# A change to a kernel

A Trainium2 kernel in Tile for eight cores. Each change is traced through the code before it is run; then its result is given, and at the end why.

## The inputs

From the reference program:

~~~python
D_MODEL = 2048
BATCH = 1
SEQ = 256
DEPTH = 1
HEAD_DIM = 128
D_MIX = D_MODEL
RET_WIDTH = D_MIX // 2
FOX_WIDTH = D_MIX - RET_WIDTH
RET_HEADS = RET_WIDTH // HEAD_DIM
FOX_HEADS = FOX_WIDTH // HEAD_DIM
RET_CHUNK = 128
FOX_BLOCK = 128
ROPE_BASE = 10000.0
N_GROUPS = 4
EXPERTS_PER_GROUP = 8
N_EXPERTS = N_GROUPS * EXPERTS_PER_GROUP
TOP_K_FINE = 2
D_EXPERT = D_MODEL // 4
N_MOD = 6
EPS = 1e-6
IN_COLS = 4 * RET_WIDTH + 3 * FOX_WIDTH + FOX_HEADS
kernel_name = "hybrid_retention_fox_hmoe_layer"
_drawn_inputs = setup_float32
def setup_float32(seed: int = 0) -> dict:
    key = jax.random.key(0)
    ks = jax.random.split(key, 24)
    f32 = jnp.float32
    dm = D_MODEL
    nrm = lambda k, shape, sc: jax.random.normal(k, shape, f32) * sc
    gain = lambda k, shape: 1.0 + 0.02 * jax.random.normal(k, shape, f32)
    w_in_main = nrm(ks[2], (DEPTH, dm, IN_COLS - FOX_HEADS), dm ** -0.5)
    w_in_forget = nrm(ks[3], (DEPTH, dm, FOX_HEADS), 0.1 * dm ** -0.5)
    return {
        "x": jax.random.normal(ks[0], (BATCH, SEQ, dm), f32),
        "c": jax.random.normal(ks[1], (BATCH, dm), f32),
        "ada_w": nrm(ks[4], (DEPTH, dm, N_MOD * dm), 0.5 * dm ** -0.5),
        "ada_b": nrm(ks[5], (DEPTH, N_MOD * dm), 0.01),
        "norm_pre_mix": gain(ks[6], (DEPTH, dm)),
        "norm_post_mix": gain(ks[7], (DEPTH, dm)),
        "w_in": jnp.concatenate([w_in_main, w_in_forget], axis=-1),
        "fox_f_bias": 2.0 + 4.0 * jax.random.uniform(ks[8], (DEPTH, FOX_HEADS), f32),
        "ret_gn_w": gain(ks[9], (DEPTH, RET_WIDTH)),
        "fox_qn_w": gain(ks[10], (DEPTH, HEAD_DIM)),
        "fox_kn_w": gain(ks[11], (DEPTH, HEAD_DIM)),
        "fox_on_w": gain(ks[12], (DEPTH, FOX_WIDTH)),
        "w_out": nrm(ks[13], (DEPTH, D_MIX, dm), D_MIX ** -0.5),
        "norm_pre_ffn": gain(ks[14], (DEPTH, dm)),
        "norm_post_ffn": gain(ks[15], (DEPTH, dm)),
        "router_coarse_w": nrm(ks[16], (DEPTH, dm, N_GROUPS), dm ** -0.5),
        "router_coarse_b": nrm(ks[17], (DEPTH, N_GROUPS), 0.01),
        "router_fine_w": nrm(ks[18], (DEPTH, dm, N_EXPERTS), dm ** -0.5),
        "router_fine_b": nrm(ks[19], (DEPTH, N_EXPERTS), 0.01),
        "w1": nrm(ks[20], (DEPTH, N_EXPERTS, dm, D_EXPERT), dm ** -0.5),
        "w3": nrm(ks[21], (DEPTH, N_EXPERTS, dm, D_EXPERT), dm ** -0.5),
        "w2": nrm(ks[22], (DEPTH, N_EXPERTS, D_EXPERT, dm), D_EXPERT ** -0.5),
    }
def setup_float32(seed=0):
    import zlib
    import numpy as np
    out = dict(_drawn_inputs(seed))
    spreads = {}
    factors = {'norm_post_ffn': 8.0, 'router_fine_b': 2.976}
    for name, (base, spread) in spreads.items():
        noise = np.random.default_rng([zlib.crc32(name.encode()), seed]).standard_normal(out[name].shape)
        drawn = base * np.exp(spread * noise) if base else spread * noise
        out[name] = __import__('jax').numpy.asarray(drawn.astype(out[name].dtype))
    for name, factor in factors.items():
        out[name] = (out[name] * factor).astype(out[name].dtype)
    return out
def setup_inputs():
    return {k: jnp.asarray(v).astype(jnp.bfloat16) for k, v in setup_float32(0).items()}
~~~

## The kernel

This version passes the check below. Parts that the changes do not touch are left out, as marked.

~~~python
import numpy as np
import concourse.bass as bass
from concourse import mybir
BF = mybir.dt.bfloat16
F32 = mybir.dt.float32
ALU = mybir.AluOpType
ACT = mybir.ActivationFunctionType
AX = mybir.AxisListType
GROUP = [list(range(8))]
D = 2048
KT = 16
CAP = 64
EPS = 1e-6
BIG = 1e30
IN_FLIGHT = 4
UNITS = 14
def input_shard_spec():
    r = ("core_a", "core_b", "hbm")
    return {"w1": (None, r, None, None), "w3": (None, r, None, None), "w2": (None, r, None, None)}
def const_tables():
    p = np.arange(128)
    inv = 10000.0 ** (-np.arange(0, 128, 2, dtype=np.float64) / 128)
    pos = (np.arange(2)[None, :] * 128 + p[:, None]).astype(np.float64)
    ang = (pos[:, :, None] * inv[None, None, :]).astype(np.float64)
    cos, sin = np.cos(ang), np.sin(ang)
    main = np.concatenate([cos.reshape(128, 128), sin.reshape(128, 128)], axis=1).astype(np.float32)
    h = np.arange(8, dtype=np.float64)
    lg = np.log1p(-np.exp2(-5.0 - h))
    dec = np.stack([lg, np.full(8, -0.5 * np.log(128.0))], axis=1)
    return main, dec.astype(np.float32)
def kernel(tc, ins, outs):
# ... lines 32 to 35 left out
    V, S, P, T = nc.vector, nc.scalar, nc.gpsimd, nc.tensor
# ... lines 37 to 42 left out
    def wdma(out, in_, depth=IN_FLIGHT):
        i = nc.sync.dma_start(out=out, in_=in_)
        if len(hist) >= depth:
            tc.add_manual_dep(
                i.ins, hist[-depth].ins.name,
                mybir.DependencyInfo(mybir.DependencyClass.Sync, mybir.DependencyReason.DATA),
                reason="pace",
            )
        hist.append(i)
        return i
# ... lines 53 to 61 left out
    ):
        def acc(shape, dt=F32):
            return pa.tile(shape, dt, tag="acc", name="acc")
        def ps(shape, dt=F32):
            return pb.tile(shape, dt, tag="ps", name="ps")
        def unit(name):
            return wp.tile([128, 4096], BF, tag="wu", name=name)
        const = keep.tile([128, 256], F32, name="const")
        cos = const[:, 0:128].rearrange("p (j d) -> p j d", j=2)
        sin = const[:, 128:256].rearrange("p (j d) -> p j d", j=2)
        wide = keep.tile([128, 384], F32, name="wide")
        ident, strict, fold = (wide[:, 128 * i:128 * i + 128] for i in range(3))
        small = keep.tile([128, 512], BF, name="small")
        identb = small[:, 0:128]
# ... lines 76 to 78 left out
        onesb = keep.tile([128, 128], BF, name="onesb")
        onesf = keep.tile([128, 128], F32, name="onesf")
        epst = keep.tile([128, 1], F32, name="epst")
# ... lines 82 to 86 left out
        P.affine_select(out=identb, in_=onesb[:], **eye)
        P.affine_select(out=ident, in_=onesf[:], **eye)
        vecs = keep.tile([44, 128], BF, name="vecs")
        vecs2 = keep.tile([40, 128], BF, name="vecs2")
        vT = keep.tile([128, 84], F32, name="vT")
        rbias = keep.tile([128, 36], BF, name="rbias")
        wr = keep.tile([128, 2, 36], BF, name="wr")
        wz = keep.tile([128, KT], BF, name="wz")
        wzs = keep.tile([128, 2, 8], BF, name="wzs")
        x_nat = keep.tile([128, 2, D], BF, name="x_nat")
        ssx = keep.tile([128, 2], F32, name="ssx")
        xof = keep.tile([128, 2, 256], F32, name="xof")
        decay = keep.tile([128, 256], F32, name="decay")
        lgam = keep.tile([128, 2], F32, name="lgam")
        fbias = keep.tile([128, 1], BF, name="fbias")
        pA = [acc([128, 512]) for _ in range(2)]
        pB = [acc([128, 385]) for _ in range(2)]
        mods = [keep.tile([128, 20], F32, name="mod_s1"), keep.tile([128, 8], F32, name="mod_s2")]
        mall = [keep.tile([128, 8, 20], F32, name="mod_a1"), keep.tile([128, 8, 8], F32, name="mod_a2")]
        cact = keep.tile([128, 16], F32, name="cact")
        cs = keep.tile([128, 16, 2], BF, name="cs")
        def rsqrt(out, in_, n, parts=128):
            S.activation(out, in_, ACT.Ln, bias=epst[0:parts, :], scale=1.0 / n)
            S.activation(out, out, ACT.Exp, scale=-0.5)
        def sigmoid(out, in_):
            V.tensor_scalar(out, in_, -40.0, None, ALU.max)
            S.activation(out, out, ACT.Exp, scale=-1.0)
            S.activation(out, out, ACT.Ln, bias=1.0)
            S.activation(out, out, ACT.Exp, scale=-1.0)
        rte = tc.sbuf_pool(name="rt", bufs=1)
        rt = rte.__enter__()
        sb = [rt.tile([128, 8, 128], F32, name="sb0")]
        rec = [rt.tile([128, 8, 128], F32, name=f"rec{j}") for j in range(2)]
        with tc.sbuf_pool(name="ph1", bufs=1) as ph1:
            xT = ph1.tile([128, KT, 256], BF, name="xT")
            def rows(name):
                return ins[name][0].rearrange("(k p) -> k p", p=128)
# ... lines 124 to 133 left out
            P.tensor_copy(strictb, strict)
            P.iota(small[:, 384:448], pattern=[[1, 64]], base=0, channel_multiplier=0, allow_small_or_imprecise_dtypes=True)
            P.iota(decay[:], pattern=[[1, 256]], base=0, channel_multiplier=-1, allow_small_or_imprecise_dtypes=True)
            P.affine_select(out=decay[:], in_=decay[:], pattern=[[1, 256]], compare_op=ALU.is_ge, fill=1e6, base=0,
                            channel_multiplier=-1)
            mod_ = keep.tile([128, 48], F32, name="mod_")
            V.tensor_reduce(mod_[:, 0:32], ident.rearrange("p (a b) -> p b a", b=32), AX.X, ALU.add)
            V.tensor_reduce(mod_[:, 32:48], ident.rearrange("p (a b) -> p b a", b=16), AX.X, ALU.add)
            V.tensor_copy(fold.rearrange("p (a b) -> p a b", b=32), mod_[:, 0:32].unsqueeze(1).to_broadcast([128, 4, 32]))
            V.memset(pick, 0.0)
            for j in range(2):
# ... lines 145 to 147 left out
            def load_x():
                for j in range(2):
                    for q in range(2):
                        wdma(x_nat[:, j, q * 1024:(q + 1) * 1024],
                             x2[j * 128:(j + 1) * 128, q * 1024:(q + 1) * 1024])
            def load_small():
# ... lines 154 to 165 left out
                ld(out=vecs2[39:40, :], in_=rows("fox_kn_w"))
                ld(out=lgam[:], in_=dec_d[own].to_broadcast([128, 2]))
                ld(out=fbias[:], in_=ins["fox_f_bias"][0:1, own].to_broadcast([128, 1]))
                ld(out=rbias[:, 0:4], in_=ins["router_coarse_b"][0:1, :].to_broadcast([128, 4]))
                ld(out=rbias[:, 4:36], in_=ins["router_fine_b"][0:1, :].to_broadcast([128, 32]))
                for name, a, b in (("router_coarse_w", 0, 4), ("router_fine_w", 4, 36)):
                    ld(out=wr[:, :, a:b], in_=ins[name][0].rearrange("(r d p) c -> r p d c", r=8, d=2)[own].rearrange(
                        "o p d c -> (o p) d c"))
            ada_u = [None] * 6
            def load_ada(m, parts=4):
                u = unit(f"ada{m}")
                uv = u[:].rearrange("p (k c) -> p k c", c=256)
                src = ada.rearrange("(k p) c -> p k c", p=128)
                n = KT // parts
                for q in range(parts):
                    wdma(uv[:, n * q:n * q + n, :], src[:, n * q:n * q + n, ds(pid_sp * 256 + m * D, 256)],
                         depth=IN_FLIGHT if parts == 4 else 3)
                    if parts == 2:
                        load_next()
                ada_u[m] = uv
# ... lines 186 to 191 left out
            def load_next():
                if small_loads:
                    o, i = small_loads.pop(0)
                    nc.sync.dma_start(out=o, in_=i)
# ... lines 196 to 219 left out
            def mod_part(m):
                pm = pmod[m] = ps([128, 2, 2])
                for j in range(2):
                    for k in range(KT):
                        T.matmul(pm[:, j, :], lhsT=ada_u[m][:, k, j * 128:(j + 1) * 128], rhs=cs[:, k, :],
                                 start=(k == 0), stop=(k == KT - 1))
                g, o = (0, 2 * m) if m < 2 else (1, 2 * m - 4)
                t = mods[g][:, o:o + 2]
                V.tensor_tensor(t, pm[:, :, 0], vT[:, 32 + 2 * m:34 + 2 * m], ALU.add)
                V.tensor_tensor(t, t, pm[:, :, 1], ALU.add)
# ... lines 230 to 236 left out
            rstd1 = ph1.tile([128, 256], F32, name="rstd1")
            sq = ph1.tile([128, KT, 256], BF, tag="s8a", name="sq")
            pq = ps([128, 256])
            for q in range(4):
                S.activation(sq[:, 4 * q:4 * q + 4, :], xT[:, 4 * q:4 * q + 4, :], ACT.Square)
            for k in range(KT):
                T.matmul(pq[:], lhsT=onesb[:], rhs=sq[:, k, :], start=(k == 0), stop=(k == KT - 1))
            rsqrt(rstd1[:], pq[:], D)
            mod_part(0)
# ... lines 246 to 251 left out
            for j in range(2):
                for k in range(KT):
                    T.matmul(psx[:, j:j + 1], lhsT=sq[:, k, j * 128:(j + 1) * 128], rhs=onesb[:, 0:1],
                             start=(k == 0), stop=(k == KT - 1))
            V.tensor_copy(ssx[:], psx[:])
            a1 = keep.tile([128, KT], F32, name="a1")
            sh1 = keep.tile([128, KT], F32, name="sh1")
            V.scalar_tensor_tensor(a1[:].rearrange("p (r j) -> p r j", j=2), mall[0][:, :, 2:4], 1.0,
                                   vT[:, 16:32].rearrange("p (r j) -> p r j", j=2), ALU.add, ALU.mult)
            V.tensor_copy(sh1[:].rearrange("p (r j) -> p r j", j=2), mall[0][:, :, 0:2])
            V.tensor_copy(wz[:].rearrange("p (r j) -> p r j", j=2).unsqueeze(3),
                          mall[0][:, :, 4:20].rearrange("p r (j c) -> p r j c", c=8)[:, :, :, ds(pid_v, 1)])
            for q in range(4):
                P.tensor_copy(win_u[q][:, :, 896], wz[:, 4 * q:4 * q + 4])
            hh = ph1.tile([128, KT, 256], BF, tag="s8a", name="hh")
            hl = ph1.tile([128, KT, 256], BF, tag="s8b", name="hl")
            tmp = [ph1.tile([128, 256], F32, name=f"tmp{i}") for i in range(3)]
            for k in range(KT):
                t = tmp[k % 3]
                V.scalar_tensor_tensor(t[:], xT[:, k, :], a1[:, k:k + 1], rstd1[:], ALU.mult, ALU.mult)
                S.activation(hh[:, k, :], t[:], ACT.Identity, bias=sh1[:, k:k + 1])
                V.scalar_tensor_tensor(hl[:, k, :], t[:], sh1[:, k:k + 1], hh[:, k, :], ALU.add, ALU.subtract)
            V.tensor_copy(xof[:], xT[:, ds(pid_v * 2, 2), :])
            sb.append(ph1.tile([128, 8, 128], F32, name="sb1"))
            for j in range(2):
                P.memset(sb[j][:], 0.0)
            logit = keep.tile([128, 2], F32, name="logit")
            a2a = tc.collective(replica_groups=GROUP, shared_outs=[r[:] for r in rec], sems=2)
            ca = a2a.__enter__()
            vret, gate, rqk, r1, r2, fqk, vfox, sqj, ss, y, fbf = (
                rt.tile(shape, F32, name=name, tag=name) for name, shape in (
                    ("vret", [128, 2, 128]), ("gate", [128, 2, 128]), ("rqk", [128, 2, 256]), ("r1", [128, 2, 256]),
                    ("r2", [128, 2, 256]), ("fqk", [128, 2, 256]), ("vfox", [128, 2, 128]), ("sqj", [128, 128]),
                    ("ss", [128, 4]), ("y", [128, 2]), ("fbf", [128, 1])))
            def section(i, j, pid):
                return rec[j][:, ds((pid + i + 1) // 8 + i, 1), :].rearrange("p o f -> p (o f)")
            def prepare(j):
# ... lines 289 to 291 left out
                rsqrt(sj, sj, 128)
                c2 = cos[:, j, :].unsqueeze(1).to_broadcast([128, 2, 64])
                r2v = r2[:, j, :].rearrange("p (a h d) -> p a h d", a=2, h=2)
                rv = rqk[:, j, :].rearrange("p (a h d) -> p a h d", a=2, h=2)
                r1v = r1[:, j, :].rearrange("p (a h d) -> p a h d", a=2, h=2)
                for a in range(2):
                    av = section(a, j, pid_v).rearrange("p (h d) -> p h d", h=2)
# ... lines 299 to 303 left out
                for i in range(2):
                    V.tensor_scalar(fqk[:, j, i * 128:(i + 1) * 128], section(4 + i, j, pid_v), sj[:, i:i + 1],
                                    None, ALU.mult)
                S.copy(vret[:, j, :], section(2, j, pid_act))
                S.copy(vfox[:, j, :], section(6, j, pid_act))
            def open_gate(j):
                sigmoid(gate[:, j, :], section(3, j, pid_v))
                V.tensor_tensor(gate[:, j, :], gate[:, j, :], section(3, j, pid_v), ALU.mult)
            def copies(j, blocks):
                for i in blocks:
                    src = pA[j][:, 128 * i:128 * i + 128] if i < 4 else pB[j][:, 128 * i - 512:128 * i - 384]
                    V.tensor_copy(sb[j][:, ds((pid_v * 7 + i) % 8, 1), :].rearrange("p o f -> p (o f)"), src)
# ... lines 316 to 318 left out
            qkT = rt.tile([128, 4, 256], F32, name="qkT", tag="qkT")
            kns = rt.tile([128, 1], F32, name="kns", tag="kns")
            def turn(i, j):
                pt = ps([128, 128])
                src = (rqk, fqk)[i // 2]
                T.transpose(pt[:], src[:, j, (i % 2) * 128:(i % 2) * 128 + 128], ident)
                js = slice(j * 128, (j + 1) * 128)
                if i < 2:
                    V.tensor_copy(qkT[:, i, js], pt[:])
                else:
                    S.activation(qkT[:, i, js], pt[:], ACT.Identity, scale=vT[:, 82:83] if i == 2 else kns[:])
            groups = ((pA, 0, 512), (pB, 512, 897))
            for j in range(2):
                js = slice(j * 128, (j + 1) * 128)
                for gs in ((groups,) if j == 0 else ((groups[0],), (groups[1],))):
                    if gs == (groups[0],):
                        V.tensor_copy(fbf[:], fbias[:])
                        S.activation(decay[:], decay[:], ACT.Exp, scale=lgam[:, 0:1], bias=lgam[:, 1:2])
                        prepare(0)
                        open_gate(0)
                    elif j:
                        pv = ps([128, 40], BF)
                        T.transpose(pv[:], vecs2[:], identb[0:40, 0:40])
                        V.tensor_copy(vT[:, 44:84], pv[:])
                        V.tensor_scalar(kns[:], vT[:, 83:84], 128.0**-0.5, None, ALU.mult)
                        copies(1, range(4))
                    for k in range(KT):
                        w = win_u[k // 4][:, k % 4]
                        if j and k == 9 and gs == (groups[1],):
                            for i in range(4):
                                turn(i, 0)
                        for i, h in enumerate((hh, hl)):
                            for dst, lo, hi in gs:
                                T.matmul(dst[j][:], lhsT=h[:, k, js], rhs=w[:, lo:hi],
                                         start=(k == 0 and i == 0), stop=(k == KT - 1 and i == 1))
                copies(j, range(4 * j, 7))
                n = ca.remote_dma_broadcast_einops(rec[j][:], sb[j][:], remote_sem=ca.sems[j],
                                                   rearrange="R p S f -> S p R f")
                ca.wait_inc(ca.sems[j], n, acquire=[rec[j][:]])
                V.tensor_copy(logit[:, j:j + 1], pB[j][:, 384:385])
            early_order.__exit__(None, None, None)
            a2a.__exit__(None, None, None)
        payload_all = keep.tile([128, 8, 2, 256], BF, name="payload_all")
        comb = keep.tile([128, 2, 4], F32, name="comb")
        pos = keep.tile([128, 2, 4], F32, name="pos")
        maskb = keep.tile([128, 2, 4], BF, name="maskb")
        wsel = keep.tile([128, 2, 2, 4], F32, name="wsel")
        sels = [keep.tile([128, 2, 4, CAP], BF, name=f"sel{i}") for i in range(2)]
        rr = keep.tile([128, 3, 2], F32, name="rr")
        ry, rx, rxy = rr[:, 0, :], rr[:, 1, :], rr[:, 2, :]
        a2 = keep.tile([128, KT], F32, name="a2")
        sh2 = keep.tile([128, KT], F32, name="sh2")
        G2 = keep.tile([128, KT], F32, name="G2")
        with tc.sbuf_pool(name="mix", bufs=1, reuse_waits="tile") as mx:
            early = {"rqk", "fqk", "qkT", "r1", "r2", "pr", "ret", "st6", "mv", "rs", "mine0"}
            def t_(name, shape, dt=F32, tag=None):
                tag = tag or name
                return (rt if tag in early else mx).tile(shape, dt, name=name, tag=tag)
            heads = [t_(f"heads{i}", [128, 8, 2, 256], BF) for i in range(2)]
            sr = t_("sr", [128, 8, 2, 39])
            er = t_("er", [128, 8, 73])
            cce = tc.collective(
                replica_groups=GROUP,
                shared_outs=[heads[0][:], heads[1][:], sr[:], er[:], payload_all[:], mall[1][:]], sems=6)
            cc = cce.__enter__()
            order = tc.manual_schedule(engines={mybir.EngineType.PE, mybir.EngineType.Pool})
            order.__enter__()
            def warm(n):
                pw = ps([128, 512])
                for _ in range(n):
                    T.matmul(pw[:], lhsT=onesb[:], rhs=x_nat[:, 0, 0:512], start=True, stop=True)
            def gather_all(n, dst, src):
                inc = cc.remote_dma_broadcast_einops(dst, src, remote_sem=cc.sems[n], repeat="R p f -> S p R f")
                return lambda full: cc.wait_inc(cc.sems[n], inc, acquire=[full])
            for m in (2, 3, 4, 5):
                mod_part(m)
            logf = t_("logf", [128, 2])
            ab = t_("ab", [128, 2])
            junk = t_("junk", [128, 256])
            lb = t_("lb", [128, 2, 128])
            uinc = t_("uinc", [128, 128])
            V.tensor_tensor(uinc[:], strict, ident, ALU.add)
            for j in range(2):
                V.tensor_scalar(y[:, j:j + 1], logit[:, j:j + 1], fbf[:], None, ALU.add)
            V.scalar_tensor_tensor(ab[:], y[:], -1.0, y[:], ALU.mult, ALU.min)
            S.activation(ab[:], ab[:], ACT.Exp)
            S.activation(ab[:], ab[:], ACT.Ln, bias=1.0)
            V.tensor_scalar(y[:], y[:], 0.0, None, ALU.min)
            V.tensor_tensor(logf[:], y[:], ab[:], ALU.subtract)
            for j in range(2):
                V.tensor_scalar(lb[:, j, :], onesf[:], logf[:, j:j + 1], None, ALU.mult)
            warm(6)
            pc = ps([128, 256])
            T.matmul(pc[:, 0:128], lhsT=lb[:, 0, :], rhs=uinc[:], start=True, stop=True)
            T.matmul(pc[:, 128:256], lhsT=lb[:, 0, :], rhs=onesf[:], start=True, stop=False)
            T.matmul(pc[:, 128:256], lhsT=lb[:, 1, :], rhs=uinc[:], start=False, stop=True)
            cum = t_("cum", [128, 256])
            cumm = t_("cumm", [128, 256])
            S.copy(cum[:], pc[:])
            for j in range(2):
                V.scalar_tensor_tensor(cumm[:, j * 128:(j + 1) * 128], strict, BIG, cum[:, j * 128:(j + 1) * 128],
                                       ALU.mult, ALU.add)
            prepare(1)
            for i in (2, 3, 0, 1):
                turn(i, 1)
            lg = t_("lg", [128, 2, 256], tag="r1")
            pe = t_("pe", [128, 2, 256], tag="r2")
            nm = t_("nm", [128, 2])
            sm = t_("sm", [128, 2])
            for j in (1, 0):
                n = (j + 1) * 128
                pS = ps([128, 256])
                T.matmul(pS[:, 0:n], lhsT=qkT[:, 2, j * 128:(j + 1) * 128], rhs=qkT[:, 3, 0:n], start=True, stop=True)
                if j == 1:
                    V.tensor_tensor(lg[:, 1, 0:128], pS[:, 0:128], cum[:, 0:128], ALU.subtract)
                V.tensor_tensor(lg[:, j, j * 128:n], pS[:, j * 128:n], cumm[:, j * 128:n], ALU.subtract)
                V.tensor_reduce(nm[:, j:j + 1], lg[:, j, 0:n], AX.X, ALU.max, negate=True)
                S.activation(pe[:, j, 0:n], lg[:, j, 0:n], ACT.Exp, bias=nm[:, j:j + 1], accum_out=sm[:, j:j + 1])
            pr = t_("pr", [128, 2, 256])
            prj = ps([128, 256])
            T.matmul(prj[:], lhsT=qkT[:, 1, 0:128], rhs=qkT[:, 0, :], start=True, stop=True)
            V.tensor_tensor(pr[:, 0, :], prj[:], decay[:], ALU.mult)
            prk = ps([128, 128])
            T.matmul(prk[:], lhsT=qkT[:, 1, 128:256], rhs=qkT[:, 0, 128:256], start=True, stop=True)
            V.tensor_tensor(pr[:, 1, 128:256], prk[:], decay[:, 0:128], ALU.mult)
            ret = t_("ret", [128, 2, 128])
# ... lines 445 to 449 left out
            for i, (j, kk) in ((1, (1, 0)), (2, (1, 1)), (0, (0, 0))):
                pt = ps([128, 128])
                T.transpose(pt[:], pe[:, j, kk * 128:(kk + 1) * 128], ident)
                if i == 2:
                    S.copy(peT[:, i, :], pt[:])
                else:
                    V.tensor_copy(peT[:, i, :], pt[:])
            po = [acc([128, 128]) for _ in range(2)]
            T.matmul(po[0][:], lhsT=pr[:, 0, 0:128], rhs=vret[:, 0, :], start=True, stop=True)
            T.matmul(po[1][:], lhsT=pr[:, 0, 128:256], rhs=vret[:, 0, :], start=True, stop=False)
            T.matmul(po[1][:], lhsT=pr[:, 1, 128:256], rhs=vret[:, 1, :], start=False, stop=True)
            pf = [acc([128, 128]) for _ in range(2)]
            T.matmul(pf[1][:], lhsT=peT[:, 1, :], rhs=vfox[:, 0, :], start=True, stop=False)
            T.matmul(pf[1][:], lhsT=peT[:, 2, :], rhs=vfox[:, 1, :], start=False, stop=True)
            T.matmul(pf[0][:], lhsT=peT[:, 0, :], rhs=vfox[:, 0, :], start=True, stop=True)
            for j in range(2):
                V.bn_stats(st6[:, j, :], po[j][:])
# ... lines 467 to 474 left out
            def send_heads(i, src):
                pt = ps([128, 256])
                for j in range(2):
                    T.transpose(pt[:, j * 128:(j + 1) * 128], src[:, j, :], ident)
                wv = vT[:, 80 + i:81 + i]
                S.activation(mine[i][:, 0, :], pt[:], ACT.Identity, scale=wv)
                V.scalar_tensor_tensor(mine[i][:, 1, :], pt[:], wv, mine[i][:, 0, :], ALU.mult, ALU.subtract)
                return gather_all(i, heads[i][:].rearrange("p r s t -> p r (s t)"), mine[i][:].rearrange("p s t -> p (s t)"))
            warm(4)
            w0 = send_heads(0, ret)
            fs = t_("fs", [128, 2])
# ... lines 486 to 499 left out
            for d in range(2):
                P.tensor_copy(gb[:, d, :], G1c[:, d:d + 1].to_broadcast([128, 128]))
            wrf = t_("wrf", [128, 2, 36])
            wrl = t_("wrl", [128, 2, 36])
# ... lines 504 to 507 left out
            for d in range(2):
                T.matmul(pg1[:, d * 128:(d + 1) * 128], lhsT=gb[:, d, :], rhs=ident, start=True, stop=True)
            G1b = t_("G1b", [128, 256])
            S.copy(G1b[:], pg1[:])
            pe_ = ps([128, 2, 36])
            for j in range(2):
                for d in range(2):
                    T.matmul(pe_[:, j, :], lhsT=xof[:, d, j * 128:(j + 1) * 128], rhs=wrl[:, d, :],
                             start=(d == 0), stop=(d == 1))
            pe2 = ps([36, 1])
# ... lines 518 to 520 left out
            V.memset(es[:, 72:73], 0.0)
            S.copy(es[:, 0:72], pe_[:].rearrange("p a c -> p (a c)"))
            S.copy(es[0:36, 72:73], pe2[:])
            w3_ = gather_all(3, er[:], es[:])
            py = [acc([128, 256]) for _ in range(2)]
            def mix_half(i):
                for j in range(2):
                    for r in range(8):
                        for s in range(2):
                            T.matmul(py[j][:], lhsT=heads[i][:, r, s, j * 128:(j + 1) * 128], rhs=wo[:, 8 * i + r, :],
                                     start=(i == 0 and r == 0 and s == 0), stop=(i == 1 and r == 7 and s == 1))
            warm(4)
            w0(heads[0][:])
            mix_half(0)
# ... lines 535 to 537 left out
            def v16(ap):
                return ap.rearrange("p (r j) -> p r j", j=2)
            P.tensor_copy(v16(sh2[:]), m2[:, :, 2:4])
            V.scalar_tensor_tensor(v16(a2[:]), m2[:, :, 4:6], 1.0, v16(vT[:, 48:64]), ALU.add, ALU.mult)
            P.tensor_tensor(v16(G2[:]), m2[:, :, 6:8], v16(vT[:, 64:80]), ALU.mult)
            ex = t_("ex", [128, 73])
            exc = t_("exc", [36, 128])
            exb = t_("exb", [128, 36])
            V.tensor_reduce(ex[:], er[:].rearrange("p r f -> p f r"), AX.X, ALU.add)
            V.tensor_copy(exc[:], ex[0:36, 72:73].to_broadcast([36, 128]))
            w1_(heads[1][:])
            mix_half(1)
# ... lines 550 to 554 left out
            for j in range(2):
                V.tensor_tensor(t[:, j, :], py[j][:], G1b[:], ALU.mult)
                for d in range(2):
                    T.transpose(ptt[j][:, d * 128:(d + 1) * 128], t[:, j, d * 128:(d + 1) * 128], ident)
                S.copy(tT[:, :, j * 128:(j + 1) * 128], ptt[j][:].rearrange("p (d t) -> p d t", d=2))
                V.tensor_copy(tb[:, j, :], t[:, j, :])
            pl = ps([128, 2, 36])
            for j in range(2):
                S.activation(junk[:], py[j][:], ACT.Square, accum_out=stats[:, j, 36:37])
                V.scalar_tensor_tensor(pe[:, j, :], t[:, j, :], 2.0, x_nat[:, j, ds(pid_v * 256, 256)],
                                       ALU.mult, ALU.mult, accum_out=stats[:, j, 37:38])
                S.activation(junk[:], t[:, j, :], ACT.Square, accum_out=stats[:, j, 38:39])
                for d in range(2):
                    T.matmul(pl[:, j, :], lhsT=tT[:, d, j * 128:(j + 1) * 128], rhs=wrl[:, d, :],
                             start=(d == 0), stop=(d == 1))
            V.tensor_copy(stats[:, :, 0:36], pl[:])
            pxc = ps([128, 36])
            T.matmul(pxc[:], lhsT=exc[:], rhs=ident[0:36, 0:36], start=True, stop=True)
            V.tensor_tensor(exb[:], pxc[:], rbias[:], ALU.add)
            w4 = gather_all(4, sr[:].rearrange("p r j f -> p r (j f)"), stats[:].rearrange("p j f -> p (j f)"))
            w5 = gather_all(5, payload_all[:].rearrange("p r j f -> p r (j f)"), tb[:].rearrange("p j f -> p (j f)"))
            w4(sr[:])
            st = t_("st", [128, 2, 39])
            V.tensor_reduce(st[:].rearrange("p j f -> p (j f)"), sr[:].rearrange("p r j f -> p (j f) r"), AX.X, ALU.add)
            u = t_("u", [128, 2])
            rsqrt(ry, st[:, :, 36], D)
            for j in range(2):
                V.tensor_scalar(u[:, j:j + 1], st[:, j, 38:39], ry[:, j:j + 1], st[:, j, 37:38], ALU.mult, ALU.add)
            for j in range(2):
                V.tensor_scalar(u[:, j:j + 1], u[:, j:j + 1], ry[:, j:j + 1], ssx[:, j:j + 1], ALU.mult, ALU.add)
            V.tensor_scalar(u[:], u[:], 0.0, None, ALU.max)
            rsqrt(rx, u[:], D)
            V.tensor_tensor(rxy, rx, ry, ALU.mult)
            lt = t_("lt", [128, 2, 36])
            for j in range(2):
                V.scalar_tensor_tensor(lt[:, j, :], ex[:, 36 * j:36 * j + 36], rx[:, j:j + 1], exb[:], ALU.mult, ALU.add)
                V.scalar_tensor_tensor(lt[:, j, :], st[:, j, 0:36], rxy[:, j:j + 1], lt[:, j, :], ALU.mult, ALU.add)
            cm = t_("cm", [128, 2])
            ce = t_("ce", [128, 2, 4])
            gp = t_("gp", [128, 2])
            pen = t_("pen", [128, 2, 4])
            fm = t_("fm", [128, 2, 32])
            m8 = t_("m8", [128, 2, 8])
            V.tensor_reduce(cm[:], lt[:, :, 0:4], AX.X, ALU.max)
            cmb = cm[:].unsqueeze(2).to_broadcast([128, 2, 4])
            V.tensor_tensor(pen[:], lt[:, :, 0:4], cmb, ALU.is_lt)
            V.tensor_tensor(ce[:], lt[:, :, 0:4], cmb, ALU.subtract)
            for j in range(2):
                V.scalar_tensor_tensor(fm[:, j, :].rearrange("p (g e) -> p g e", g=4),
                                       pen[:, j, :].unsqueeze(2).to_broadcast([128, 4, 8]), -BIG,
                                       lt[:, j, 4:36].rearrange("p (g e) -> p g e", g=4), ALU.mult, ALU.add)
                V.max(m8[:, j, :], fm[:, j, :])
            S.activation(ce[:], ce[:], ACT.Exp)
            V.tensor_reduce(gp[:], ce[:], AX.X, ALU.add)
            fo = t_("fo", [128, 2, 4])
            V.tensor_copy(fo[:], fm[:, :, ds(pid_v * 4, 4)])
            V.tensor_tensor(maskb[:], fo[:], m8[:, :, 1:2].to_broadcast([128, 2, 4]), ALU.is_ge)
            warm(29)
            pp = acc([128, 2, 4])
            T.matmul(pp[:, 0, :], lhsT=strictb, rhs=maskb[:, 0, :], start=True, stop=True)
            T.matmul(pp[:, 1, :], lhsT=onesb[:], rhs=maskb[:, 0, :], start=True, stop=False)
            T.matmul(pp[:, 1, :], lhsT=strictb, rhs=maskb[:, 1, :], start=False, stop=True)
            warm(4)
            for i, r_ in enumerate((rx, rxy)):
                V.tensor_tensor(wsel[:, i], maskb[:], r_.unsqueeze(2).to_broadcast([128, 2, 4]), ALU.mult)
            e2 = t_("e2", [128, 2])
            p1 = t_("p1", [128, 2])
            c1 = t_("c1", [128, 2, 4])
            def weights():
                V.tensor_tensor(e2[:], m8[:, :, 1], m8[:, :, 0], ALU.subtract)
                S.activation(e2[:], e2[:], ACT.Exp)
                V.scalar_tensor_tensor(p1[:], e2[:], 1.0, gp[:], ALU.add, ALU.mult)
                V.reciprocal(p1[:], p1[:])
                V.tensor_tensor(e2[:], e2[:], p1[:], ALU.mult)
                for j in range(2):
                    V.tensor_scalar(c1[:, j, :], fo[:, j, :], m8[:, j, 0:1], p1[:, j:j + 1], ALU.is_equal, ALU.mult)
                    V.tensor_scalar(comb[:, j, :], fo[:, j, :], m8[:, j, 1:2], e2[:, j:j + 1], ALU.is_equal, ALU.mult)
                V.tensor_tensor(comb[:], c1[:], comb[:], ALU.add)
            eq = keep.tile([128, 2, 4, CAP], BF, name="eq")
            V.tensor_tensor(eq[:], iotab.unsqueeze(1).unsqueeze(1).to_broadcast([128, 2, 4, CAP]),
                            pp[:].unsqueeze(3).to_broadcast([128, 2, 4, CAP]), ALU.is_equal)
            for i in range(2):
                V.tensor_tensor(sels[i][:], eq[:], wsel[:, i].unsqueeze(3).to_broadcast([128, 2, 4, CAP]), ALU.mult)
            weights()
            V.scalar_tensor_tensor(pos[:], pp[:], 1.0, maskb[:], ALU.add, ALU.mult)
            V.tensor_scalar(pos[:], pos[:], -1.0, None, ALU.add)
            w5(payload_all[:])
            order.__exit__(None, None, None)
            cce.__exit__(None, None, None)
        rte.__exit__(None, None, None)
        wxe = tc.sbuf_pool(name="wx", bufs=1)
        wx = wxe.__enter__()
        w13 = []
        for e in range(4):
            us = []
            for name in ("w1", "w3"):
                src = ins[name][0, e].rearrange("(k p) c -> p k c", p=128)
                for h in range(2):
                    if (e, name, h) == (3, "w3", 0):
                        ut = wx.tile([128, 4096], BF, name="w_extra")
                    else:
                        ut = unit(f"{name}_{e}_{h}")
                    uv = ut[:].rearrange("p (k c) -> p k c", c=512)
                    for q in range(4):
                        wdma(uv[:, 2 * q:2 * q + 2, :], src[:, 8 * h + 2 * q:8 * h + 2 * q + 2, :],
                             depth=3 if e < 2 else IN_FLIGHT)
                    us.append(uv)
# ... lines 662 to 678 left out
        with tc.sbuf_pool(name="moe", bufs=1, reuse_waits="tile") as mo:
            def m_(name, shape, dt=F32):
                return mo.tile(shape, dt, name=name)
            zover = m_("zover", [128, 2, D], BF)
            P.memset(zover[:], 0.0)
            def overflow(mo, pos, comb, rx, rxy, a2, sh2, zover):
                with tc.sbuf_pool(name="over", bufs=1) as ov_:
                    def o_(name, shape, dt=F32):
                        return ov_.tile(shape, dt, name=name)
                    def stream(i):
                        return ov_.tile([128, 4, 512], BF, tag=f"ws{i % 2}", name="ws")
                    selo = o_("selo", [128, 3, 2, CAP], BF)
                    hn = o_("hn", [CAP, D], BF)
                    hgo = o_("hgo", [128, KT, CAP], BF)
                    hf = o_("hf", [128, 4, CAP])
                    an = o_("an", [CAP, 512])
# ... lines 695 to 698 left out
                    with tc.For_i(0, 256 // CAP - 1, 1):
                        V.tensor_scalar(pos[:], pos[:], -float(CAP), None, ALU.add)
                        with tc.For_i(0, 4, 1) as e:
# ... lines 702 to 705 left out
                            for c in range(4):
# ... lines 707 to 718 left out
                                kc = slice(4 * c, 4 * c + 4)
                                V.tensor_tensor(hf[:], pt[:], a2[:, kc].unsqueeze(2).to_broadcast([128, 4, CAP]), ALU.mult)
                                V.tensor_tensor(hgo[:, kc, :], hf[:], sh2[:, kc].unsqueeze(2).to_broadcast([128, 4, CAP]),
                                                ALU.add)
                            pt = ps([CAP, 2, 128], BF)
# ... lines 724 to 745 left out
                            for c in range(4):
# ... lines 747 to 752 left out
                                for j in range(2):
                                    pz = ps([128, 512])
                                    T.matmul(pz[:], lhsT=co[:, j, :], rhs=yo[:], start=True, stop=True)
                                    zv = zover[:, j, c * 512:(c + 1) * 512]
                                    V.tensor_tensor(zv, zv, pz[:], ALU.add)
            pn = ps([128, 4])
            for j in range(2):
                T.matmul(pn[:], lhsT=onesb[:], rhs=maskb[:, j, :], start=(j == 0), stop=(j == 1))
            most = m_("most", [128, 1])
            mosti = m_("mosti", [128, 1], mybir.dt.int32)
            V.tensor_reduce(most[:], pn[:], AX.X, ALU.max)
            V.tensor_copy(mosti[:], most[:])
            fullest = nc.values_load(mosti[0:1, 0:1], min_val=0, max_val=256)
            selx, selt = sels
            selw = m_("selw", [128, 2, 4, CAP], BF)
            hg = m_("hg", [128, KT, 4 * CAP], BF)
            for k in range(KT):
                pg = ps([128, 4 * CAP])
                for j in range(2):
                    T.matmul(pg[:], lhsT=x_nat[:, j, k * 128:(k + 1) * 128],
                             rhs=selx[:, j].rearrange("p e c -> p (e c)"), start=(j == 0), stop=False)
                for j in range(2):
                    T.matmul(pg[:], lhsT=payload_all[:, k // 2, j, (k % 2) * 128:(k % 2) * 128 + 128],
                             rhs=selt[:, j].rearrange("p e c -> p (e c)"), start=False, stop=(j == 1))
                if k % 2:
                    S.activation(hg[:, k, :], pg[:], ACT.Identity, scale=a2[:, k:k + 1], bias=sh2[:, k:k + 1])
                else:
                    V.tensor_scalar(hg[:, k, :], pg[:], a2[:, k:k + 1], sh2[:, k:k + 1], ALU.mult, ALU.add)
            V.tensor_tensor(selw[:], eq[:], comb[:].unsqueeze(3).to_broadcast([128, 2, 4, CAP]), ALU.mult)
            cT = m_("cT", [2 * CAP, 2, 2, 128], BF)
            for pr_ in range(2):
                pt = ps([2 * CAP, 2, 128], BF)
                for j in range(2):
                    T.transpose(pt[:, j, :], selw[:, j, 2 * pr_:2 * pr_ + 2, :].rearrange("p e c -> p (e c)"), identb)
                V.tensor_copy(cT[:, pr_], pt[:])
            aT = m_("aT", [128, 4, 4, CAP], BF)
            su = [m_(f"su{i}", [128, 4 * CAP]) for i in range(2)]
            for e in range(4):
                u = []
                for w in range(2):
                    pu = acc([128, 4, CAP])
                    for h in range(2):
                        for m in range(4):
                            for k in range(8 * h, 8 * h + 8):
                                T.matmul(pu[:, m, :], lhsT=w13[e][2 * w + h][:, k % 8, m * 128:(m + 1) * 128],
                                         rhs=hg[:, k, e * CAP:(e + 1) * CAP], start=(k == 0 and m == 0), stop=(k == KT - 1 and m == 3))
                    u.append(pu)
                s = su[e % 2]
                u1, u3 = (x_[:].rearrange("p m c -> p (m c)") for x_ in u)
                sigmoid(s[:], u1)
                V.tensor_tensor(s[:], s[:], u1, ALU.mult)
                V.tensor_tensor(aT[:, e].rearrange("p m c -> p (m c)"), s[:], u3, ALU.mult)
            own = m_("own", [128, 2, 2, 32], BF)
            V.memset(own[:], 0.0)
            for j in range(2):
                idc = identb[:, ds(pid_v * 16, 16)]
                V.tensor_copy(own[:, 0, j, j * 16:(j + 1) * 16], idc)
                V.tensor_scalar(own[:, 1, j, j * 16:(j + 1) * 16], idc, ry[:, j:j + 1], None, ALU.mult)
            px = ps([128, 512])
            for c in range(4):
                po_ = px[32 * c:32 * c + 32, :]
                for j in range(2):
                    T.matmul(po_, lhsT=own[:, 0, j, :], rhs=x_nat[:, j, c * 512:(c + 1) * 512],
                             start=(j == 0), stop=False)
                for j in range(2):
                    T.matmul(po_, lhsT=own[:, 1, j, :], rhs=payload_all[:, 2 * c:2 * c + 2, j, :],
                             start=False, stop=(j == 1))
            x1n = m_("x1n", [128, 512])
            V.tensor_copy(x1n[:], px[:])
            gb2 = m_("gb2", [128, KT, 32])
            P.tensor_copy(gb2[:], G2[:].unsqueeze(2).to_broadcast([128, KT, 32]))
            pgb = ps([128, 512])
            for c in range(4):
                for d in range(4):
                    T.matmul(pgb[32 * c:32 * c + 32, d * 128:(d + 1) * 128], lhsT=gb2[:, 4 * c + d, :], rhs=ident,
                             start=True, stop=True)
            G2b = m_("G2b", [128, 512])
            S.copy(G2b[:], pgb[:])
            with tc.If(fullest > CAP):
                overflow(mo, pos, comb, rx, rxy, a2, sh2, zover)
            with tc.sbuf_pool(name="tail", bufs=1, reuse_waits="tile") as tl:
                def n_(name, shape, dt=F32):
                    return tl.tile(shape, dt, name=name)
                zr = [n_(f"zr{c}", [128, 2, 512], BF) for c in range(4)]
                oall = n_("oall", [128, 2, 2048], BF)
                cce = tc.collective(replica_groups=GROUP, shared_outs=[z[:] for z in zr] + [oall[:]], sems=7)
                cc = cce.__enter__()
                sq3 = n_("sq3", [128, 2])
                V.memset(sq3[:], 0.0)
                un = n_("un", [128, 512])
                junk3 = n_("junk3", [128, 512])
                pieces = [(0, 512), (512, 512), (1024, 512), (1536, 256), (1792, 256)]
                incs, zrs = [], []
                def finish(n):
                    c0, w = pieces[n]
                    cc.wait_inc(cc.sems[n], incs[n], acquire=[zrs[n]])
                    c, o = divmod(c0, 512)
                    b = slice(32 * c, 32 * c + 32)
                    zv = zrs[n].rearrange("p (j f) -> p j f", j=2)
                    pfin = acc([128, 512])
                    for j in range(2):
                        T.matmul(pfin[b, 0:w], lhsT=pick[:, j, :], rhs=zv[:, j, :], start=(j == 0), stop=(j == 1))
                    S.activation(junk3[b, o:o + w], pfin[b, 0:w], ACT.Square, accum_out=sq3[b, o // 256:o // 256 + 1])
                    V.tensor_tensor(un[b, o:o + w], pfin[b, 0:w], G2b[b, o:o + w], ALU.mult)
                for n, (c0, w) in enumerate(pieces):
                    c, o = divmod(c0, 512)
                    ysb = []
                    for pr_ in range(2):
                        pyb = acc([2 * CAP, 512])
                        for m in range(4):
                            for i in range(2):
                                T.matmul(pyb[i * CAP:(i + 1) * CAP, 0:w], lhsT=aT[:, 2 * pr_ + i, m, :],
                                         rhs=w2u[c][pr_][:, i, m, o:o + w], start=(m == 0), stop=(m == 3))
                        yb = tl.tile([2 * CAP, 512], BF, tag=f"yb{pr_}", name=f"yb{n}_{pr_}")
                        S.copy(yb[:, 0:w], pyb[:, 0:w])
                        ysb.append(yb)
                    zs = tl.tile([128, 1024], BF, tag=f"zs{n % 2}", name=f"zs{n}")[:, 0:2 * w].rearrange(
                        "p (j f) -> p j f", j=2)
                    for j in range(2):
                        pz = ps([128, 512])
                        if j and w < 512:
                            T.matmul(pz[:, 0:w], lhsT=identb, rhs=zover[:, j, c0:c0 + w], start=True, stop=False)
                        for pr_ in range(2):
                            T.matmul(pz[:, 0:w], lhsT=cT[:, pr_, j, :], rhs=ysb[pr_][:, 0:w],
                                     start=(pr_ == 0 and not (j and w < 512)), stop=(pr_ == 1))
                        if j and w < 512:
                            S.copy(zs[:, j, :], pz[:, 0:w])
                        else:
                            V.tensor_tensor(zs[:, j, :], pz[:, 0:w], zover[:, j, c0:c0 + w], ALU.add)
# ... lines 882 to 911 left out
~~~

## The check

Each version is built for the chip and then run in the instruction-level simulator with its race detector on. The run must end, and the outputs must be finite and agree with the reference within bounds. A version can fail by a data race, a semaphore race, a deadlock, NaN or inf, wrong values, a read of memory that it has not written, or a refusal by the build. The simulator fills memory that was never written with NaN and refuses most reads of bytes that still belong to an earlier tile. Tile gives a tile its slot at its first write; tiles of one tag take their slots in the order in which the code first writes them, while other ready work may be reordered; a deadlock over slots is found when the kernel is built.

## Change 1, to the kernel above

~~~diff
--- before.py
+++ after.py
@@ -369,6 +369,7 @@
         a2 = keep.tile([128, KT], F32, name="a2")
         sh2 = keep.tile([128, KT], F32, name="sh2")
         G2 = keep.tile([128, KT], F32, name="G2")
+        G2b = keep.tile([128, 512], F32, name="G2b")
         with tc.sbuf_pool(name="mix", bufs=1, reuse_waits="tile") as mx:
             early = {"rqk", "fqk", "qkT", "r1", "r2", "pr", "ret", "st6", "mv", "rs", "mine0"}
             def t_(name, shape, dt=F32, tag=None):
@@ -609,7 +610,15 @@
             fo = t_("fo", [128, 2, 4])
             V.tensor_copy(fo[:], fm[:, :, ds(pid_v * 4, 4)])
             V.tensor_tensor(maskb[:], fo[:], m8[:, :, 1:2].to_broadcast([128, 2, 4]), ALU.is_ge)
-            warm(29)
+            gb2 = t_("gb2", [128, KT, 32], tag="r1")
+            P.tensor_copy(gb2[:], G2[:].unsqueeze(2).to_broadcast([128, KT, 32]))
+            pgb = ps([128, 512])
+            for c in range(4):
+                for d in range(4):
+                    T.matmul(pgb[32 * c:32 * c + 32, d * 128:(d + 1) * 128], lhsT=gb2[:, 4 * c + d, :], rhs=ident,
+                             start=True, stop=True)
+            S.copy(G2b[:], pgb[:])
+            warm(18)
             pp = acc([128, 2, 4])
             T.matmul(pp[:, 0, :], lhsT=strictb, rhs=maskb[:, 0, :], start=True, stop=True)
             T.matmul(pp[:, 1, :], lhsT=onesb[:], rhs=maskb[:, 0, :], start=True, stop=False)
@@ -819,15 +828,6 @@
                              start=False, stop=(j == 1))
             x1n = m_("x1n", [128, 512])
             V.tensor_copy(x1n[:], px[:])
-            gb2 = m_("gb2", [128, KT, 32])
-            P.tensor_copy(gb2[:], G2[:].unsqueeze(2).to_broadcast([128, KT, 32]))
-            pgb = ps([128, 512])
-            for c in range(4):
-                for d in range(4):
-                    T.matmul(pgb[32 * c:32 * c + 32, d * 128:(d + 1) * 128], lhsT=gb2[:, 4 * c + d, :], rhs=ident,
-                             start=True, stop=True)
-            G2b = m_("G2b", [128, 512])
-            S.copy(G2b[:], pgb[:])
             with tc.If(fullest > CAP):
                 overflow(mo, pos, comb, rx, rxy, a2, sh2, zover)
             with tc.sbuf_pool(name="tail", bufs=1, reuse_waits="tile") as tl:
~~~

### Trace

1. The diff, hunk by hunk.
 - Hunk 1 adds `G2b = keep.tile([128, 512], F32, name="G2b")`: 2048 bytes per partition in `keep`.
 - Hunk 2 replaces `warm(29)` with `gb2` under tag "r1", a Pool copy from `G2`, `pgb` of tag "ps", 16 matmuls, `S.copy(G2b[:], pgb[:])`, and `warm(18)`.
 - Hunk 3 removes the same block from the `moe` pool, along with its two tiles of 2048 bytes.
 - No semaphore changes.

2. Which slot does `gb2` take? `t_` evaluates `(rt if tag in early else mx)`, and "r1" is in `early`, so the tile belongs to `rt`, one slot. The original `r1` is [128, 2, 256] F32, or 2048 bytes. `gb2` is 16 x 32 x 4 = 2048 bytes. The slot does not grow.

3. Does an earlier "r1" tile still have a reader after `gb2` is written? The order is `r1` (used through `prepare(1)`), then `lg`, then `gb2`. The last printed read of `lg` is `S.activation(pe[:, j, 0:n], lg[:, j, 0:n], ...)`, with j = 0 as the last trip. The later `pe[:, j, :]` write goes to tag "r2". `t` and `tT` are created in left-out lines; even if one had tag "r1", their last printed reads are the Square and `pl` loops, ahead of `w4`. Tile's release makes the Pool write wait for those readers, and none of them depends on `gb2`.

4. Is `G2` complete? `P.tensor_tensor(v16(G2[:]), m2[:, :, 6:8], v16(vT[:, 64:80]), ALU.mult)` fills all 16 columns: 8 ranks by 2. It stands earlier in the same manual Pool order, and Tile tracks the read after write. The Trainium skill's GPSIMD page warns that consecutive Pool instructions are no barrier between Q7 cores. Here each partition reads its own `G2` row, besides Tile's dependency. The Pool operands are SBUF only.

5. Could the manual order deadlock? PE now holds pgb's matmuls before `warm(18)` and `pp`; they need `gb2`. Pool's `gb2` stands after `w4(sr[:])` and before `w5(payload_all[:])`. It needs `G2` and old readers only, all written earlier. Neither `sr` nor the already issued gathers need `pgb`. No edge leads back.

6. PSUM: `pgb` is [128, 512] F32, 2048 bytes, one bank. Trip c=0, d=0 writes partitions 0..31, columns 0..127; c=1, d=2 writes 32..63, columns 256..383; c=3, d=3 writes 96..127, columns 384..511. All bytes are written. Each matmul has `start=True, stop=True`. The skill's PSUM page states that `first_mm` clears bits over bank x quadrant but not data, and no group here accumulates, so clearing costs nothing. `lhsT` is [128, 32] and `rhs` is `ident`, both F32, giving `G2` at column 4c+d broadcast over 32 rows.

7. Ring of "ps": earlier tiles `pl` and `pxc` are drained by `V.tensor_copy(stats[:, :, 0:36], pl[:])` and the `exb` add, both before this place. `pgb` is freed by `S.copy`, which needs only `pgb` and a fresh `G2b`. The `warm` tiles have no readers, so the ring can advance. `warm(18)` instead of 29 changes only scratch work.

8. Does `G2b` reach its reader? `V.tensor_tensor(un[b, o:o + w], pfin[b, 0:w], G2b[b, o:o + w], ALU.mult)` in `finish` finds the name in the enclosing scope. `keep` outlives `mx`, `rt` and `moe`, and all 512 columns were copied. The block does not use `rx`, routing or `x_nat`, so an earlier run gives the same numbers. `overflow` does not take `G2b` in its argument list.

9. Space, in bytes, with 32-byte rounding and 14 units assumed from `UNITS`. `keep` comes to 30080, now 32128. `rt` with the early tags comes to about 32512; units 14 x 8192 = 114688; printed `ph1` 32768. The sum is 212096 against about 212992 (208 KiB). For `mix`, printed tiles are about 29792, giving 209120, so 3872 remain for tiles from left-out lines (among them `peT`, `mine[1]`, `gb`, `tb`, `es`, `stats`, `t`, `tT`), whose tags are not printed. Both pool opening and those tags are left out, so the totals cannot be completed. This stays an open risk; no printed line exceeds the limit. `moe` gets 4096 lighter, 2048 net of the addition to `keep`.

10. Weighing: the data flow closes at each place. The riskiest new access is the `gb2` write over the "r1" slot, closed by the last read of `lg` in the softmax activation and by Tile's release. The remaining threat is a refusal for space from the 2048 bytes in `keep`, possible but not shown. The forecast is a pass.

Verdict before the run: it passes the check (chance of passing: 73 in 100).

### Result

The version was refused by the build.

~~~text
ValueError: Not enough space for pool "mix" with 34.28125 kb per partition, max_allocated=0 in MemoryType.SB. There was 32.71875 kb per partition left
Pool allocated at kernel.py:421
~~~

## Trying a fix

The build cannot place pool "mix": it asks for 34.28125 kb per partition and finds 32.71875 kb, so 1.5625 kb, or 1600 bytes, are missing. The change adds `G2b = keep.tile([128, 512], F32, name="G2b")`, 2048 bytes that stay reserved while "mix" is open; without them 34.71875 kb would be left and the pool would fit with 448 bytes over. `gb2` costs nothing, since it takes the equally large "r1" slot of `rt`. Step 9 left this open with a partial sum. A repair needs 2048 bytes that survive `mx` and `rt` without enlarging `keep`. `xof` in `keep` is [128, 2, 256] F32, exactly that size, and its last printed read is the `pe_` matmuls, ahead of the copy into `G2b`. A bf16 `G2b` would save only 1024 bytes.

~~~diff
--- before.py
+++ after.py
@@ -370,5 +370,5 @@
         sh2 = keep.tile([128, KT], F32, name="sh2")
         G2 = keep.tile([128, KT], F32, name="G2")
-        G2b = keep.tile([128, 512], F32, name="G2b")
+        G2b = xof[:].rearrange("p d t -> p (d t)")
         with tc.sbuf_pool(name="mix", bufs=1, reuse_waits="tile") as mx:
             early = {"rqk", "fqk", "qkT", "r1", "r2", "pr", "ret", "st6", "mv", "rs", "mine0"}
@@ -618,5 +618,5 @@
                     T.matmul(pgb[32 * c:32 * c + 32, d * 128:(d + 1) * 128], lhsT=gb2[:, 4 * c + d, :], rhs=ident,
                              start=True, stop=True)
-            S.copy(G2b[:], pgb[:])
+            S.copy(G2b, pgb[:])
             warm(18)
             pp = acc([128, 2, 4])
~~~

`keep` returns to its former size, so "mix" should fit with 448 bytes over. Tile orders the copy from `pgb` behind the `pe_` matmuls that read `xof`, and they need nothing from `pgb`. `finish` reads the same 512 columns through the view. The new risk is a later read of `xof` in left-out lines, which would get gains instead of inputs; none is likely, as the tail takes its residual from `x1n`. A pass is expected. Chance of passing: 88 in 100.

The patched version passed the check.

The run confirms that without the 2048 added bytes "mix" fits and that the outputs stay within bounds; the patched version was not run on a chip. The patch cures the fault and keeps the early computation whole. The try's "A repair needs 2048 bytes" was too strict: 1600 bytes freed in "mix" or in what is open around it would also let the pool fit. The patch gives up `xof`'s contents from the copy on. That no left-out line reads them later was the try's guess, and the passing check bears it out. The 448 spare bytes are arithmetic and were not printed by the run.

## Why change 1 failed

A pool must fit in what the already open allocations leave per partition, which the build's message shows. Before the change `G2b` lived only in "moe", so `keep` did not carry it while "mix" was open. Deleting `gb2` and `G2b` from "moe" gives no relief, because "moe" is opened after "mix" closes.

On a chip. The build refuses this version, so no program exists and nothing reaches a chip.

The trace in hindsight. Step 9 reached the right place and closed it wrongly: "no printed line exceeds the limit". Its 29792 printed bytes for `mix` recount correctly, leaving 3872 by its own sum. It then named further tiles without sizing them, though printed uses suggest sizes.

`peT[:, i, :]` with three indices of 128, if F32, is 1536. `mine[1]`, laid out like the `heads` it sends to, is 1024. `gb[:, d, :]` is 1024 if F32, and `tb`, sent to `payload_all`, is 1024. `es` with 73 columns and `stats` with 2 x 39 pad to 320 each. That is 5248, already over 3872, provided these take their own slots: `early` lists `mine0` but none of these names. The tags were not printed, so this was strong evidence, not proof.

The room that step 9 estimated for "mix", 33664 bytes, was 160 more than the build found. Steps 2 to 6 and 8 rest on data flow that the patched version shares, apart from where `G2b` lives, and its pass agrees with them.

To carry over. When a tile that takes its own slot moves from a late pool into one held across an earlier, nearly full pool, add its bytes at that earlier pool's opening, and size tiles whose declarations are unseen from the shapes at their uses. Space freed in a pool opened later does not count.
